# A change to a kernel

A Trainium2 kernel in raw Bass. Each change is traced through the code before it is run; then its result is given, and at the end why.

## The inputs

From the reference program:

~~~python
D_MODEL = 1024
BATCH = 1
SEQ = 256
DEPTH = 1
MIX_WIDTH = D_MODEL
S5_WIDTH = D_MODEL // 4
S5_GROUP_DIM = 16
S5_GROUPS = S5_WIDTH // S5_GROUP_DIM
S5_STATE = 64
SSD_INNER = MIX_WIDTH - S5_WIDTH
SSD_HEAD_DIM = 64
SSD_HEADS = SSD_INNER // SSD_HEAD_DIM
SSD_GROUPS = 4
SSD_HPG = SSD_HEADS // SSD_GROUPS
SSD_STATE = 128
SSD_CONV = 4
SSD_CHUNK = 128
SSD_CONV_DIM = SSD_INNER + 2 * SSD_GROUPS * SSD_STATE
IN_COLS = S5_WIDTH + SSD_INNER + SSD_CONV_DIM + SSD_HEADS
MEM_LEN = 256
XA_HEADS = 4
XA_HEAD_DIM = D_MODEL // XA_HEADS
D_FF = 256 * ((8 * D_MODEL // 3 + 255) // 256)
FFN_CONV = 3
NORM_EPS = 1e-6
DEPTH_2 = 2
N_MIXERS = 3
ROPE_THETA = 500000.0
BLOCK = 128
NEG_INF = -1e30
SWA_HEADS = 16
SWA_KV_HEADS = 4
SWA_HEAD_DIM = D_MODEL // SWA_HEADS
SWA_GROUP = SWA_HEADS // SWA_KV_HEADS
SWA_WINDOW = 128
SWA_ROT = SWA_HEAD_DIM // 4
RWKV_HEAD_DIM = 64
RWKV_HEADS = D_MODEL // RWKV_HEAD_DIM
RWKV_DECAY_LORA = 64
RWKV_A_LORA = 64
RWKV_GATE_LORA = 160
def setup_inputs(seed=0):
    out = dict(first_inputs(seed))
    for name, value in second_inputs(seed + 1).items():
        if name != "x":
            out[name + "_2"] = value
    return out
def setup_inputs(seed=0):
    import zlib
    import numpy as np
    out = dict(_drawn_inputs(seed))
    spreads = {}
    factors = {'s5_lambda_re': 200.0,
     's5_lambda_im': 3.067,
     's5_log_dt': 3.193,
     's5_b_re': 4.183,
     's5_b_im': 4.206,
     's5_c_re': 4.318,
     's5_c_im': 4.279,
     'ssd_conv_b': 3.603,
     'ssd_d': 4.634,
     'ssd_norm_w': 2.705,
     'xa_norm_w': 8.0,
     'mem_norm_w': 8.0,
     'ffn_norm_w': 3.228,
     'ffn_conv_b': 8.0,
     'swa_q_gain_2': 7.111,
     'swa_k_gain_2': 7.47,
     'swa_sinks_2': 8.0,
     'rwkv_w1_2': 4.171,
     'rwkv_w2_2': 4.148,
     'rwkv_lnx_b_2': 24.393,
     'ffn_conv_b_2': 3.328,
     'rwkv_lnx_w_2': 3.202}
    for name, (base, spread) in spreads.items():
        noise = np.random.default_rng([zlib.crc32(name.encode()), seed]).standard_normal(out[name].shape)
        drawn = base * np.exp(spread * noise) if base else spread * noise
        out[name] = __import__('jax').numpy.asarray(drawn.astype(out[name].dtype))
    for name, factor in factors.items():
        out[name] = (out[name] * factor).astype(out[name].dtype)
    return out
~~~

## The kernel

This version passes the check below. Parts that the changes do not touch are left out, as marked.

~~~python
import math
from contextlib import ExitStack
import concourse.bass as bass
import numpy as np
from concourse import mybir
D = 1024
T = 256
P = 128
TT = T // P
KB = D // P
S5_W, S5_TILES = 256, 8
INNER, HEADS, GROUPS = 768, 12, 4
# ... lines 13 to 15 left out
FB = 22
# ... lines 17 to 23 left out
RING = 3
CHUNKS = [("w_in", 6), ("xa_k", 2), ("xa_v", 2), ("w_out", 2), ("xa_q", 2), ("xa_o", 2),
          ("up0", 11), ("down0", 6), ("qkv", 3), ("swa_o", 2), ("up1", 11), ("down1", 6),
          ("rw_k_a", 1), ("lora1", 1), ("lora2", 1), ("rw_k_b", 1), ("rw_r", 2), ("rw_v", 2), ("rw_o", 2),
          ("up2", 11), ("down2", 6)]
FIRST_CHUNK, _n = {}, 0
for _name, _count in CHUNKS:
    FIRST_CHUNK[_name] = _n
    _n += _count
N_CHUNKS = _n
BANKS = 8
LEVELS = 6
STEPS = [(0, 0), (1, 0), (0, 1), (1, 1)]
# ... lines 37 to 54 stand in the diff
    return G["s5_bu_a"] + j if j < 4 else G["s5_bu_b"] + j - 4
def memory_group(name, i):
# ... lines 57 to 61 left out
def norm_group(norm, tt):
    return G[f"tx_{norm}_" + "ab"[1 - tt if norm == "ffn2" else tt]]
def key_products(j, src, half_pair):
    half = half_pair // 2
    return [(f"ab{j}{src}{half}{pp}", 1, "pair") for pp in range(2)]
def levels_of(j, lv):
    out = []
    for h in HALVES:
        out += [(f"yl{j}{lv}{h}", 1, "pair"), (f"tt{j}{lv}{h}", 1, "pair")] if lv else []
    return out + [(f"tl{j}{lv}{h}", 1, "pair") for h in HALVES]
def tail_groups(j, piece):
    return [(f"{piece}{j}{h}", 1, "pair" if piece[0] == "u" else 6 + h) for h in HALVES]
GATE_AT = {(3, 4): 1, (3, 5): 0}
TAIL_AT = {0: "xs", 1: "u1", 2: "x2", 3: "u2", 4: "ys", 5: "ss"}
def core_pieces(j, lv):
# ... lines 77 to 81 left out
    if (j, lv) in KEYS_AT:
        out += [("bk%d%d" % KEYS_AT[j, lv], 1, "pair")]
    if lv >= 4 and j + 1 < len(STEPS):
        out += key_products(j + 1, 0, 2 * (lv - 4))
    if (j, lv) in GATE_AT:
        out += [("gate%d" % GATE_AT[j, lv], 1, "pair")]
    if (j, lv) == (0, 2):
        out += [("tx_bonus", 1, 7)]
    if (j, lv) == (3, 5):
        out += [("ty1", 1, "pair")]
    return out
def _groups():
    out = [("tx_mix", 4), ("xbc", 7), ("tx_mem", 4), ("u", 1), ("dt", 1), ("s5_bu_a", 4, 0, 1, 2, 3), ("z", 4, 4, 5, 6, 7),
# ... lines 95 to 111 stand in the diff
    for j in range(len(STEPS)):
        for lv in range(LEVELS):
            out += levels_of(j, lv)
            out += core_pieces(j, lv)
        out += [(f"tf{j}{h}", 1, "pair") for h in HALVES]
# ... lines 117 to 123 stand in the diff
    first, bank_of, earlier, read_at = {}, [], [], []
# ... lines 125 to 135 stand in the diff
                banks = [kind[i]]
            reads[banks[0]] += 1
            earlier.append(sorted({users[b] for b in banks if b in users}))
            read_at.append((banks[0], reads[banks[0]]))
            for b in banks:
                users[b] = len(bank_of)
            bank_of.append(banks[0])
    return first, bank_of, earlier, read_at
G, BANK_OF, EARLIER, READ_AT = place_groups()
def chunk_last_group():
    last = {}
    def put(name, ends):
        for i, e in enumerate(ends):
            last[FIRST_CHUNK[name] + i] = e
    x = G["xbc"]
    put("w_in", [x + 1, x + 3, x + 5, G["dt"], G["z"] + 1, G["z"] + 3])
    for name in ("xa_k", "xa_v"):
        put(name, [memory_group(name, 1), memory_group(name, 3)])
    for name in ("xa_q", "rw_v"):
        put(name, [G[name] + 1, G[name] + 3])
    put("rw_r", [rw_group("rw_r", 1), rw_group("rw_r", 3)])
    for name in ("rw_k_a", "rw_k_b"):
        put(name, [G[name] + 1])
    for name, n in (("w_out", 2), ("xa_o", 2), ("swa_o", 2), ("rw_o", 2), ("qkv", 3)):
# ... lines 160 to 166 stand in the diff
CHUNK_LAST = chunk_last_group()
LENT = {FIRST_CHUNK["rw_o"]: G["ys21"], FIRST_CHUNK["rw_o"] + 1: G["ys21"], FIRST_CHUNK["up2"]: G["u231"]}
COLS = [("mix_norm", 8), ("lam_re", 8), ("lam_im", 8), ("log_dt", 8), ("s5_d", 2),
        ("conv_w", 4 * CONVB), ("conv_b", CONVB), ("ssd_norm", XB), ("xa_norm", 8), ("mem_norm", 8),
        ("ffn_norm0", 8), ("ffn_norm1", 8), ("ffn_norm2", 8), ("tok_norm0", 8), ("tok_norm1", 8),
        ("fcw0", 3 * FB), ("fcb0", FB), ("fcw1", 6 * FB), ("fcb1", 2 * FB),
        ("fcw2", 6 * FB), ("fcb2", 2 * FB),
# ... lines 174 to 185 left out
N_ROWS = _n
# ... lines 187 to 206 left out
    for fb in range(KB):
# ... lines 208 to 251 left out
def lay_out(i):
# ... lines 253 to 298 left out
    rows = np.concatenate([i["ssd_dt_bias"][0], i["ssd_a_log"][0], i["ssd_d"][0],
# ... lines 300 to 333 left out
def build(nc, io):
    ctx = ExitStack()
    with ctx:
        def sb(name, n, dt=F32):
            return ctx.enter_context(nc.sbuf_tensor(name, [P, n], dt))
        def sem(name):
            return ctx.enter_context(nc.semaphore(name))
# ... lines 341 to 353 left out
        rows = sb("rows", N_ROWS)
        small = sb("small", 900)
        ARENA = 30720
        arena = sb("arena", ARENA)
# ... lines 358 to 375 left out
        def row(name, n, k=0):
            return rows[:, ROW[name] + k:ROW[name] + k + n]
        ident = c_("ident", P)
        psum_full = sem("psum_full")
        bank_read = [sem(f"bank{i}_read") for i in range(BANKS)]
        chunk_in = [sem(f"chunk_in{i}") for i in range(RING)]
        def bank_sem(n):
            return bank_read[BANK_OF[n]]
        def when_read(n):
            return bank_read[READ_AT[n][0]], READ_AT[n][1]
        in_x = [sem(f"in_x{tt}") for tt in range(TT)]
        first_columns_in = sem("first_columns_in")
        down_chunk_used = sem("down_chunk_used")
# ... lines 389 to 400 left out
        s5_gelu_in = sem("s5_gelu_in")
        y_gated = sem("y_gated")
# ... lines 403 to 408 stand in the diff
        y_centred = sem("y_centred")
        y_normalised = sem("y_normalised")
# ... lines 411 to 476 left out
        def b_(n, width=512):
            return bank[BANK_OF[n]][:, 0:width]
# ... lines 479 to 517 left out
        qT = qT.rearrange("p (k t) -> p k t", k=KB)
        oT = oT.rearrange("p (k t) -> p k t", k=KB)
# ... lines 520 to 525 stand in the diff
        qkv = qkv.rearrange("p (t d) -> p t d", t=TT)
        w_sq = w_sq.rearrange("p (t d) -> p t d", t=TT)
# ... lines 528 to 530 left out
        slot = [arena[:, 2048 * i:2048 * i + 2048] for i in range(15)]
# ... lines 532 to 534 left out
        r_AR5 = [arena[:, 4096 + 4096 * d:8192 + 4096 * d].rearrange("p (k i a t) -> p k i a t", k=KB, i=TT, a=2)
# ... lines 536 to 544 left out
        whole = [slice(0, P - 1), slice(P - 1, T)]
# ... lines 546 to 587 left out
        r_mid = [mx[:, 16 * d:16 * d + 16] for d in range(2)]
        r_bon = tiny(32)
# ... lines 590 to 595 stand in the diff
        @block.sync
        def _(sync):
            for tt in range(TT):
                sync.wait_ge(in_x[tt], 16)
            first, first_src = [ap.rearrange("p (k c) -> p k c", k=KB) for ap in (ring[:, 0, :], io["wall"][0, :, :])]
            sync.dma_start(first[:, :, 0:256], first_src[:, :, 0:256]).then_inc(first_columns_in, 16)
            sync.dma_start(first[:, :, 256:512], first_src[:, :, 256:512]).then_inc(chunk_in[0], 16)
            for n in range(1, N_CHUNKS):
                if n == RING:
                    sync.dma_start(memraw, io["mem_tok"].rearrange("p (t d) -> p t d", t=TT)).then_inc(in_mem, 16)
                if n == FIRST_CHUNK["rw_o"]:
                    sync.wait_ge(psum_full, G["ab2011"] + 1)
                    sync.dma_start(gate_w, io["wall"][FIRST_CHUNK["lora2"], :, 2 * D:4 * D]).then_inc(in_gate, 16)
                    sync.wait_ge(psum_full, G["ab3011"] + 1)
                    for i in range(2):
                        sync.dma_start(lnx[:, i * D:(i + 1) * D], io["wide"][1 + i:2 + i, :].to_broadcast([P, D])).then_inc(in_lnx, 16)
                if n >= RING:
                    before = n - RING
                    if n in LENT:
                        sync.wait_ge(psum_full, LENT[n] + 1)
                    elif CHUNK_LAST[before] is not None:
                        sync.wait_ge(psum_full, CHUNK_LAST[before] + 1)
                    else:
                        i, k = [(i, before - FIRST_CHUNK[f"down{i}"]) for i in range(3)
                                if 0 <= before - FIRST_CHUNK[f"down{i}"] < 5][0]
                        sync.wait_ge(down_chunk_used, 5 * i + k + 1)
                sync.dma_start(ring[:, n % RING, :], io["wall"][n, :, :]).then_inc(chunk_in[n % RING], 16)
        @block.scalar
        def _(act):
            steps = [0]
            def step(instruction):
                steps[0] += 1
                instruction.then_inc(act_step, 1)
            def settle():
                act.wait_ge(act_step, steps[0])
            A = nc.scalar.activation
            for tt in range(TT):
                act.dma_start(x[:, tt, :], io["x_tok"][:, tt * D:(tt + 1) * D]).then_inc(in_x[tt], 16)
            act.dma_start(cst[:, :], io["cst"]).then_inc(in_cst, 16)
            act.dma_start(prm[:, :], io["prm"]).then_inc(in_prm, 16)
            def square(k, tt, c, src, junk):
# ... lines 637 to 644 stand in the diff
                act.wait_ge(in_x[tt], 16)
                for c in range(2):
# ... lines 647 to 660 left out
            for i in range(7):
# ... lines 662 to 669 left out
                if i == 1:
                    for loaded, dst, src in ((in_rows, rows[:, :], io["rows"].to_broadcast([P, N_ROWS])),
# ... lines 672 to 682 left out
            A(uT, b_(G["u"]), ACT.Copy).then_inc(bank_sem(G["u"]), 1)
# ... lines 684 to 697 left out
            for i in range(2):
                act.wait_ge(psum_full, G["cb"] + i + 1)
                A(cb[:, i * 512:i * 512 + 512], b_(G["cb"] + i), ACT.Copy).then_inc(bank_sem(G["cb"] + i), 1)
            for q in range(3):
# ... lines 702 to 704 left out
                A(out, b_(n).rearrange("p (f t c) -> p f t c", f=2, t=TT), ACT.Copy).then_inc(bank_sem(n), 1)
            act.wait_ge(psum_full, G["b_tok"] + 1)
            A(btok, b_(G["b_tok"]), ACT.Copy).then_inc(bank_sem(G["b_tok"]), 1)
            def memory_values(i):
# ... lines 709 to 711 left out
                A(v_xa[:, tt, c * 512:c * 512 + 512], b_(n), ACT.Copy).then_inc(bank_sem(n), 1)
# ... lines 713 to 717 left out
            for i in range(4):
                n = memory_group("xa_k", i)
                act.wait_ge(psum_full, n + 1)
                A(kT[:, 2 * i:2 * i + 2, :], b3(n, 2, T), ACT.Copy).then_inc(bank_sem(n), 1)
# ... lines 722 to 725 left out
            for q in range(2):
                n = G["state"] + q
                act.wait_ge(psum_full, n + 1)
                A(prevT[:, 384 * q:384 * q + 384], b_(n, 384), ACT.Copy).then_inc(bank_sem(n), 1)
# ... lines 730 to 746 left out
            for i in range(4):
                n = G["xa_q"] + i
                act.wait_ge(psum_full, n + 1)
                A(qT[:, 2 * i:2 * i + 2, :], b3(n, 2, T), ACT.Copy).then_inc(bank_sem(n), 1)
# ... lines 751 to 758 left out
            for h in range(XA_H):
                n = G[f"xa_t{h}"]
                act.wait_ge(psum_full, n + 1)
                A(pT_xa[:, (h % 2) * 512:(h % 2) * 512 + 512], b_(n), ACT.Copy).then_inc(bank_sem(n), 1)
                n = G[f"xa_ov{h}"]
                act.wait_ge(psum_full, n + 1)
                A(oT[:, 2 * h:2 * h + 2, :], b3(n, 2, T), ACT.Copy).then_inc(bank_sem(n), 1)
            for tt in range(TT):
                squares_of_x(3, tt, "xa_o")
            act.wait_ge(psum_full, norm_group("ffn0", 1) + 1 + 1)
            act.dma_start(fnw, io["wide"][0:1, :].to_broadcast([P, D])).then_inc(in_fnw, 16)
            act.dma_start(swc, io["swc"]).then_inc(in_swc, 16)
            def ffn(i, value_conv):
                for c in range(11):
# ... lines 773 to 775 left out
                    nb_ = FB if i == 0 else 2 * FB
                    act.wait_ge(psum_full, n + 1)
                    if c >= 2:
                        act.wait_ge(act_ready, at - 1)
                    for j in range(2):
                        fb = 2 * c + j
                        ins = A(f_acc[:, (c % 2) * 512 + j * T:][:, :T], b_(n)[:, j * T:(j + 1) * T], ACT.Identity,
                                scale=col(f"fcw{i}", tap * nb_ + fb), bias=col(f"fcb{i}", fb))
                    ins.then_inc(gate_tap, 1)
                    if value_conv:
                        act.wait_ge(psum_full, n + 1 + 1)
                        for j in range(2):
                            fb = FB + 2 * c + j
                            ins = A(f_val[:, (c % 2) * 512 + j * T:][:, :T], b_(n + 1)[:, j * T:(j + 1) * T],
                                    ACT.Identity, scale=col(f"fcw{i}", tap * nb_ + fb), bias=col(f"fcb{i}", fb))
                        ins.then_inc(value_tap, 1)
# ... lines 792 to 797 stand in the diff
                for c in range(2):
                    square(5, tt, c, x, xn[:, tt, :])
            def qkv_out(tt, c):
                n = tile_group("qkv", tt, c)
                act.wait_ge(psum_full, n + 1)
                if c == 0:
                    A(qkv[:, tt, :].rearrange("p (m n) -> p m n", n=256)[:, 0:6:5, :], b3(n, 2, 256), ACT.Copy)
                    A(w_sq[:, tt, 0:256], b_(n, 256), ACT.Square).then_inc(bank_sem(n), 1)
                else:
                    at = slice(512 * c - 256, 512 * c + 256)
                    A(qkv[:, tt, at], b_(n), ACT.Copy)
# ... lines 809 to 826 left out
            def window_columns(u):
                n = G[f"sw_t{u}"]
                act.wait_ge(psum_full, n + 1)
                A(w_pT[:, (u % 4) * 1024:][:, :1024].rearrange("p (b n) -> p b n", b=2), pair_(n), ACT.Copy).then_inc(bank_sem(n), 1)
            def window_out(q):
                n = G[f"sw_ov{q}"]
                act.wait_ge(psum_full, n + 1)
                A(w_oT[:, 2 * q:2 * q + 2, :], b3(n, 2, T), ACT.Copy).then_inc(bank_sem(n), 1)
# ... lines 835 to 844 left out
            for tt in range(TT):
                squares_of_x(6, tt, "swa_o")
# ... lines 847 to 852 stand in the diff
                n = rw_group("rw_k", i)
                act.wait_ge(psum_full, n + 1)
                A(r_kT3[:, 2 * i:2 * i + 2, :], b3(n, 2, T), ACT.Copy)
# ... lines 856 to 879 left out
            def receptance_out(i):
                n = rw_group("rw_r", i)
                act.wait_ge(psum_full, n + 1)
                A(three(r_rT)[:, 2 * i:2 * i + 2, :], b3(n, 2, T), ACT.Copy).then_inc(bank_sem(n), 1)
            act.wait_ge(masks_made, 1)
            keys_out(0)
            for i in range(2):
                n = G["lora_w"] + i
                act.wait_ge(psum_full, n + 1)
                A(r_low[:, i * T:(i + 1) * T], b_(n, T), (ACT.Tanh, ACT.Copy)[i]).then_inc(bank_sem(n), 1)
# ... lines 890 to 912 left out
            for i in range(4):
# ... lines 914 to 916 left out
                A(r_vt[:, tt, c * 512:c * 512 + 512], b_(n), ACT.Copy).then_inc(bank_sem(n), 1)
            def evict_pair(dst, n):
                act.wait_ge(psum_full, n + 1)
                A(dst, quads_(n), ACT.Copy).then_inc(bank_sem(n), 1)
            def evict_turned(dst, n):
                act.wait_ge(psum_full, n + 1)
                A(dst, turned_(n), ACT.Copy).then_inc(bank_sem(n), 1)
# ... lines 924 to 927 left out
            def tail(j, piece):
                d = STEPS[j][0]
                for h in HALVES:
                    n = G[f"{piece}{j}{h}"]
                    act.wait_ge(psum_full, n + 1)
                    if piece[0] == "x":
                        A(Xb[h], b_(n), ACT.Copy).then_inc(bank_sem(n), 1)
                    else:
                        low = (piece == "u1") == (d == 0)
                        at = slice(0, HD) if low else slice(HD, P)
                        A(Ub[h][at].rearrange("p (b n) -> p b n", b=2), pair_(n)[at, :, 0:256], ACT.Copy).then_inc(bank_sem(n), 1)
            def y_tokens(tt):
                n = G[f"ty{tt}"]
                act.wait_ge(psum_full, n + 1)
                A(r_yt[:, tt, :].rearrange("p (b n) -> p b n", b=2), pair_(n), ACT.Copy).then_inc(bank_sem(n), 1)
            def y_columns(tt):
                for q in range(2):
                    n = G[f"tx_y{tt}"] + q
                    act.wait_ge(psum_full, n + 1)
                    A(r_oT[:, 4 * q:4 * q + 4, tt * P:(tt + 1) * P], b3(n, 4, P), ACT.Copy).then_inc(bank_sem(n), 1)
            for j in range(len(STEPS)):
                for lv in range(LEVELS):
# ... lines 950 to 952 left out
                    if (j, lv) in KEYS_AT:
# ... lines 954 to 958 left out
                        A(out, pair_(n).rearrange("p a (k c) -> p a k c", k=4), ACT.Copy).then_inc(bank_sem(n), 1)
                    if (j, lv) in GATE_AT:
# ... lines 961 to 963 left out
                        A(gate_t[:, tt * D:(tt + 1) * D].rearrange("p (b n) -> p b n", b=2), pair_(n), ACT.Copy).then_inc(bank_sem(n), 1)
# ... lines 965 to 968 left out
            for tt in (1, 0):
                act.wait_ge(y_centred, 2 - tt)
                A(gn_sq[:, tt * D:(tt + 1) * D], r_yt[:, tt, :], ACT.Square).then_inc(gn_square, 1)
# ... lines 972 to 975 left out
                if tt == 1:
                    y_tokens(0)
# ... lines 978 to 985 stand in the diff
            act.wait_ge(out_done, 16 * 2 * TT)
        @block.tensor
        def _(pe):
            mm = nc.tensor.matmul
            def free(n):
                for before in EARLIER[n]:
                    pe.wait_ge(*when_read(before))
            def chunk(name, i=0):
                n = FIRST_CHUNK[name] + i
                pe.wait_ge(chunk_in[n % RING], 16 * (n // RING + 1))
                return w(name, i)
# ... lines 997 to 1021 left out
            def features_after_norm(k, norm, name, xT):
                wc = chunk(name)
                order = (1, 0) if norm == "ffn2" else (0, 1)
                for tt in order:
                    if tt == order[1]:
                        norm_transposes(k, tt, norm_group(norm, tt), xn)
                    for q in range(2):
                        pe.wait_ge(*when_read(norm_group(norm, tt) + q))
# ... lines 1030 to 1190 left out
                    n = tile_group("w_out", tt, c)
# ... lines 1192 to 1203 left out
            for h in range(XA_H):
                n = G[f"xa_s{h}"]
                free(n)
                pe.wait_ge(*when_read(G["xa_q"] + h))
# ... lines 1208 to 1229 left out
            tokens_to_norm("xa_o", oT, 3, "ffn0")
            def ffn(i, k, after):
                features_after_norm(k, f"ffn{i}", f"up{i}", h_mid)
                for c in range(1, 11):
                    wc = chunk(f"up{i}", c)
# ... lines 1235 to 1263 stand in the diff
            def turn_heads(n, c0):
                free(n)
# ... lines 1266 to 1270 left out
            def last_heads(blocks):
                n, wc = tile_group("qkv", 1, 2), chunk("qkv", 2)
# ... lines 1273 to 1278 left out
            for q in range(2):
                pe.wait_ge(*when_read(norm_group("swa", 0) + q))
            for c in (0, 1):
                heads_of_tile(0, c)
            norm_transposes(5, 1, norm_group("swa", 1), xn)
            for q in range(2):
                pe.wait_ge(*when_read(norm_group("swa", 1) + q))
# ... lines 1286 to 1450 left out
            def tile_of(j):
                d, order = STEPS[j]
# ... lines 1453 to 1473 left out
            def turn(n, blocks_):
# ... lines 1475 to 1513 left out
            def x_start(j, h):
                d, order = STEPS[j]
# ... lines 1516 to 1531 left out
            def block_solve(j, h, piece):
                first = STEPS[j][0]
# ... lines 1534 to 1545 left out
            def x_finish(j, h):
                first = STEPS[j][0]
# ... lines 1548 to 1557 left out
            def y_out(j, h):
                d, order = STEPS[j]
# ... lines 1560 to 1678 left out
        def _(dve):
            steps = [0]
            def step(instruction):
                steps[0] += 1
                instruction.then_inc(dve_step, 1)
            def settle():
                dve.wait_ge(dve_step, steps[0])
# ... lines 1686 to 1689 left out
            def do(instruction):
                step(instruction)
                settle()
# ... lines 1693 to 1700 left out
            def residual(name, tt):
                for c in range(2):
                    n = tile_group(name, tt, c)
# ... lines 1704 to 1709 stand in the diff
                    normalise(k, tt, x, xn)
                    transposed(tt, norm_group(norm, tt), h_mid, gain)
# ... lines 1712 to 1728 left out
            halves = [col("conv_w", 0, 4 * CONVB), col("conv_b", 0, CONVB), col("fcw0", 0, 3 * FB), col("fcb0", 0, FB),
                      col("w0", 0, 16)]
            for i in (1, 2):
                halves += [col(f"fcw{i}", t * 2 * FB, FB) for t in range(3)] + [col(f"fcb{i}", 0, FB)]
# ... lines 1733 to 1805 left out
            stt(wi, wi, -1.0, t0, ALU.mult, ALU.subtract).then_inc(s5_cw, 1)
# ... lines 1807 to 1821 left out
            for j in range(S5_TILES):
# ... lines 1823 to 1845 left out
                if j == 6:
# ... lines 1847 to 1850 left out
                    tt_(dec, acs[:, 24:48], acs[:, 0:24], ALU.subtract).then_inc(acs_sub, 1)
# ... lines 1852 to 1952 left out
            def ffn(i):
                nb_ = FB if i == 0 else 2 * FB
                shifts = [(1, 1), (2, 0)] if i == 0 else [(1, 0), (-1, 2)]
                def taps(n, acc, first_fb):
                    for m, (s, tap) in enumerate(shifts):
# ... lines 1958 to 1964 left out
                        if m == 0:
                            settle()
                    ins.then_inc(bank_sem(n), 1)
                def finish(c):
                    at = 11 * i + c
                    acc, th, val = (f[:, (c % 2) * 512:][:, :512] for f in (f_acc, f_th, f_val))
# ... lines 1971 to 1973 left out
                    out = actT[:, 2 * c:2 * c + 2, :].rearrange("p k t -> p (k t)")
                    if i == 0:
# ... lines 1976 to 1978 left out
                        dve.wait_ge(*when_read(n + 1))
                        V.tensor_copy(mx[:, 0:1], mhalf).then_inc(act_ready, 1)
# ... lines 1981 to 1986 stand in the diff
                    taps(n, f_acc[:, (c % 2) * 512:][:, :512], 2 * c)
                    if i:
                        dve.wait_ge(value_tap, 11 * (i - 1) + c + 1)
# ... lines 1990 to 2000 stand in the diff
                normalise(5, tt, x, xn)
                transposed(tt, norm_group("swa", tt), h_mid, "tok_norm0")
# ... lines 2003 to 2005 left out
            def head_norms(tt, h0, count):
                for c in ((0, 1) if h0 == 0 else (2,)):
                    dve.wait_ge(*when_read(tile_group("qkv", tt, c)))
                part, root = qss[:, 20 * tt + h0:][:, :count], qrs[:, 20 * tt + h0:][:, :count]
                do(V.tensor_reduce(part, h64b(w_sq[:, tt, HD * h0:][:, :HD * count]), AX, ALU.add))
                do(ts_(part, part, 1 / HD, EPS, ALU.mult, ALU.add))
                do(newton_root(root, part, qrt[:, 0:count]))
                qk = h64b(qkv[:, tt, HD * h0:][:, :HD * count])
# ... lines 2014 to 2017 left out
                do(tt_(qk[:, keys:count, 0:rot], qk[:, keys:count, 0:rot], tiled(row("q_gain", rot), count - keys), ALU.mult))
                x1, x2 = qk[:, :, 0:HALF_ROT], qk[:, :, HALF_ROT:rot]
                cos_ = tiled(swc[:, SWC["cos"] + tt * HALF_ROT:][:, :HALF_ROT], count)
                sin_ = tiled(swc[:, SWC["sin"] + tt * HALF_ROT:][:, :HALF_ROT], count)
                t = [w_rope[:, m * 160:][:, :HALF_ROT * count].rearrange("p (h c) -> p h c", h=count) for m in range(4)]
                for m, (a, b) in enumerate(((x1, cos_), (x2, sin_), (x2, cos_), (x1, sin_))):
                    step(tt_(t[m], a, b, ALU.mult))
                settle()
                step(tt_(x1, t[0], t[1], ALU.subtract))
# ... lines 2027 to 2033 left out
            def window_max(u):
# ... lines 2035 to 2041 left out
                tt_(dsk[:, at], nb[:, at], sink_neg[:, at], ALU.subtract).then_inc(sw_max, 1)
# ... lines 2043 to 2069 left out
            settle()
# ... lines 2071 to 2073 left out
            def difference(part):
                at, half = whole[part // 2], slice(4 * (part % 2), 4 * (part % 2) + 4)
                before, after = slice(at.start, at.stop), slice(at.start + 2, at.stop + 2)
                do(tt_(x_diff[:, half, at], hT[:, half, before], hT[:, half, after], ALU.add))
                stt(x_diff[:, half, at], x_diff[:, half, at], 0.5, h_mid[:, half, at], ALU.mult, ALU.subtract).then_inc(diff_ready, 1)
                dve.wait_ge(diff_ready, part + 1)
            def mix(k, dst, blocks, at=slice(0, T)):
                for kb in blocks:
                    ins = stt(dst[:, kb, at], x_diff[:, kb, at], col("mu", 8 * k + kb), h_mid[:, kb, at], ALU.mult, ALU.add)
# ... lines 2083 to 2096 stand in the diff
            transposed(1, norm_group("rw", 1), h_mid, "tok_norm1")
            for q in range(2):
                dve.wait_ge(*when_read(norm_group("rw", 1) + q))
# ... lines 2100 to 2116 left out
            settle()
# ... lines 2118 to 2127 left out
            for d in range(2):
# ... lines 2129 to 2136 left out
                tt_(flat, flat, spread(r_mid[d], P), ALU.subtract).then_inc(cum_done, 1)
# ... lines 2138 to 2146 left out
            def decayed_keys(d):
# ... lines 2148 to 2152 left out
                before = 1 if d else -1
# ... lines 2154 to 2222 left out
            def y_sum(j, h):
                d, order = STEPS[j]
# ... lines 2225 to 2254 left out
            def group_norm(tt):
# ... lines 2256 to 2262 left out
                tt_(y16, y16, spread(mean, HD), ALU.subtract).then_inc(y_centred, 1)
# ... lines 2264 to 2273 left out
            dve.wait_ge(masks_made, 1)
# ... lines 2275 to 2308 left out
                y_sum(3, h)
            group_norm(0)
# ... lines 2311 to 2317 stand in the diff
            def step(instruction):
                steps[0] += 1
                instruction.then_inc(pool_step, 1)
            def settle():
                pool.wait_ge(pool_step, steps[0])
            g = nc.gpsimd
            def do(instruction):
                step(instruction)
                settle()
            def inverse_root(out, src, n, count, eps, name):
                do(g.tensor_scalar(src, src, 1 / count, eps, ALU.mult, ALU.add))
# ... lines 2329 to 2371 left out
            for j in range(S5_TILES):
# ... lines 2373 to 2380 left out
                m(Ei[:, j, :], sq1[:, T:2 * T], sq2[:, 0:T], ALU.subtract).then_inc(s5_h, 1)
# ... lines 2382 to 2389 left out
            g.tensor_copy(masks[:, :], masks_in).then_inc(masks_made, 1)
# ... lines 2391 to 2419 left out
def kernel(**inputs):
# ... lines 2421 to 2425 left out
    for name, a in arrays.items():
        io[name] = nc.dram_tensor(f"in_{name}", a.shape, mybir.dt.from_np(a.dtype), kind="ExternalInput").ap()
    io["y"] = nc.dram_tensor("out_y", (T, D), F32, kind="ExternalOutput").ap()
# ... lines 2429 to 2431 left out
~~~

## The check

Each version is built for the chip and then run in the instruction-level simulator with its race detector on. The run must end, and the outputs must be finite and agree with the reference within bounds. A version can fail by a data race, a semaphore race, a deadlock, NaN or inf, wrong values, a read of memory that it has not written, or a refusal by the build. The simulator fills memory that was never written with NaN and refuses most reads of bytes that still belong to an earlier tile.

## Change 1, to the kernel above

~~~diff
--- before.py
+++ after.py
@@ -37,18 +37,27 @@
 HALVES = (0, 1)
 SIDE = (slice(0, HD), slice(HD, P))
 KEYS_AT = {(0, 4): (0, 0), (0, 5): (0, 1), (2, 0): (1, 0), (2, 1): (1, 1)}
-def then_norm(name, first, norm):
-    return [(name + "_a", first), (f"tx_{norm}_a", 2), (name + "_b", 4 - first), (f"tx_{norm}_b", 2)]
+def then_norm(name, norm):
+    return [(name + "_a", 3), (f"tx_{norm}_a", 2), (name + "_b", 1), (f"tx_{norm}_b", 2)]
+DOWN_PRODUCTS = (1, 2, 6, 5, 3, 7, 4)
+def down_groups(name, norm=None):
+    out = [(name + "_first", 5, "turn", 0, 1, 2, 3, 4), (name + "_p7", 1, "turn", 5)]
+    out += [(f"tx_{norm}_a", 2, "turn", 7, 0)] if norm else []
+    return out + [(name + "_p4", 1, "turn", 6), (name + "_turned", 0, "turn")]
 QKV_ORDER = [(0, 0), (0, 1), (1, 0), (1, 1), (0, 2), (1, 2)]
 def tile_group(name, tt, c):
     if name == "qkv":
         n = QKV_ORDER.index((tt, c))
         return G["qkv_a"] + n if n < 2 else G["qkv_b"] + n - 2 if n < 5 else G["qkv_c"]
-    first = 2 if name[:4] == "down" else 3
+    if name[:4] == "down":
+        return G[name + "_first"] + (1, 4)[c] if tt == 0 else G[name + ("_p4", "_p7")[c]]
     if name == "rw_o":
         return (G["rw_o_c"], G["rw_o_b"])[c] if tt == 0 else G["rw_o_a"] + c
     at = 2 * tt + c
-    return G[name + "_a"] + at if at < first else G[name + "_b"] + at - first
+    return G[name + "_a"] + at if at < 3 else G[name + "_b"] + at - 3
+def product_group(name, product):
+    order = DOWN_PRODUCTS.index(product)
+    return G[name + "_first"] + order if order < 5 else G[f"{name}_p{product}"]
 def rw_group(name, i):
     return G[name + "_a"] + i if i < 2 else G[name + "_b"] + i - 2
 def s5_group(j):
@@ -95,17 +104,17 @@
            ("s5_bu_b", 4, 0, 1, 2, 3), ("cb", 2, 4, 5), ("x_tok", 3, 6, 7, 4), ("b_tok", 1, 5), ("xa_k_a", 2, 6, 7), ("acs", 1, 4),
            ("xa_k_b", 2, 5, 6), ("s5_y", 1), ("state", 2), ("row0", 4), ("xa_v_a", 1), ("s5_glu", 1), ("row1", 4), ("xa_v_b", 1),
            ("diag0", 2), ("diag1", 2), ("off", 2), ("xa_v_c", 2), ("tx_ssd", 3),
-           *then_norm("w_out", 3, "xa"), ("xa_q", 4)]
+           *then_norm("w_out", "xa"), ("xa_q", 4)]
     out += [(f"xa_s{h}", 1) for h in range(XA_H)]
     out += [x for h in range(XA_H) for x in ((f"xa_t{h}", 1), (f"xa_ov{h}", 1))]
-    out += then_norm("xa_o", 3, "ffn0") + [("up0", 22)] + then_norm("down0", 2, "swa")[:-1]
+    out += then_norm("xa_o", "ffn0") + [("up0", 22)] + down_groups("down0", "swa")
     out += [("qkv_a", 2, 0, 1), ("tx_swa_b", 2, 2, 3), ("qkv_b", 3, 4, 5, 7), ("k_tr", 1, 6), ("q_tr_a", 2, 2, 3)]
     out += [("sw_s0", 1, "pair0"), ("sw_s1", 1, "pair1"), ("qkv_c", 1, 6)]
     for u in range(8):
         out += [(f"sw_s{u + 2}", 1, f"pair{u % 2}")] * (u < 6) + [(f"sw_t{u}", 1, "pair2")] + [("q_tr_b", 2, 7, 6)] * (u == 1)
         out += [(f"sw_ov{u // 2 - 1}", 1, 6 + u // 2 % 2)] * (u > 0 and u % 2 == 0)
     out += [("sw_ov3", 1, 6)]
-    out += [("swa_o_a", 3, 0, 1, 7), ("tx_ffn1_a", 2, 2, 3), ("swa_o_b", 1, 4), ("tx_ffn1_b", 2, 5, 0), ("up1", 22), *then_norm("down1", 2, "rw"),
+    out += [("swa_o_a", 3, 0, 1, 7), ("tx_ffn1_a", 2, 2, 3), ("swa_o_b", 1, 4), ("tx_ffn1_b", 2, 5, 0), ("up1", 22), *down_groups("down1", "rw"), ("tx_rw_b", 2),
             ("rw_k_a", 2), ("lora_w", 1), ("lora_a", 1), ("wl", 8), ("lora_g", 1), ("rw_k_b", 2), ("al", 8), ("kk_ss", 1),
             ("rw_r_a", 2), ("kk_bc", 4), ("rw_r_b", 2), ("rw_v", 4), ("bonus", 1, 7)]
     out += key_products(0, 0, 0) + key_products(0, 0, 2)
@@ -117,7 +126,7 @@
     for piece in ("xs", "u1", "x2", "u2", "ys"):
         out += tail_groups(3, piece)
     out += [("tx_y1", 2), ("ty0", 1, "pair"), ("rw_o_a", 2), ("tx_y0", 2), ("rw_o_c", 1), ("tx_ffn2_a", 2), ("rw_o_b", 1), ("tx_ffn2_b", 2)]
-    out += [("up2", 22), ("down2_a", 2), ("down2_b", 2)]
+    out += [("up2", 22), *down_groups("down2")]
     return out
 FIXED_PAIRS = {f"pair{i}": [2 * i, 2 * i + 1] for i in range(3)}
 def place_groups():
@@ -125,11 +134,15 @@
     users, reads, single, pair = {}, [0] * BANKS, 0, 0
     for name, count, *kind in _groups():
         first[name] = len(bank_of)
+        if name[-7:] == "_turned":
+            single = (single + 6) % BANKS
         for i in range(count):
             if not kind:
                 banks, single = [single], (single + 1) % BANKS
             elif kind[0] == "pair":
                 banks, pair = [2 * pair, 2 * pair + 1], (pair + 1) % 3
+            elif kind[0] == "turn":
+                banks = [(single + kind[1 + i]) % BANKS]
             elif kind[0] in FIXED_PAIRS:
                 banks = FIXED_PAIRS[kind[0]]
             else:
@@ -160,7 +173,7 @@
         put(name, [tile_group(name, 0 if name == "rw_o" else 1, c) for c in range(n)])
     for i in range(3):
         put(f"up{i}", [G[f"up{i}"] + 2 * c + 1 for c in range(11)])
-        put(f"down{i}", [None] * 5 + [tile_group(f"down{i}", 1, 1)])
+        put(f"down{i}", [None] * 5 + [tile_group(f"down{i}", 0, 1)])
     put("lora1", [G["lora_g"]])
     put("lora2", [G["al"] + 7])
     return last
@@ -403,6 +416,9 @@
         ssd_sumsq = sem("ssd_sumsq")
         xa_max = sem("xa_max")
         act_ready = sem("act_ready")
+        act_sums = sem("act_sums")
+        weight_sums = sem("weight_sums")
+        first_product = sem("first_product")
         sw_max = sem("sw_max")
         masks_made = sem("masks_made")
         cum_done = sem("cum_done")
@@ -520,6 +536,12 @@
         actT, f_acc, f_th, f_val = carve(8192, FB * T, 2 * 512, 2 * 512, 2 * 512)
         actT = actT.rearrange("p (k t) -> p k t", k=FB)
         fnw = carve(0, D)[0]
+        a_pairs = actT.rearrange("p (g o) t -> p g o t", o=2)
+        a_sum = [arena[:, at:at + 512 * n].rearrange("p (m g t) -> p m g t", m=4, t=P) for at, n in ((5120, 6), (25088, 5))]
+        T12, T34 = [[arena[:, at:at + 2048].rearrange("p (m g n) -> p m g n", m=2, g=2) for at in ats]
+                    for ats in ((3072, 16896, 20992), (1024, 18944, 23040))]
+        p1 = f_acc[:, 0:512]
+        p5 = f_th[:, 0:512]
         swc = carve(29000, N_SWC)[0]
         qkv, w_sq, w_qT, w_kT, w_rope, w_p, w_pT, w_oT = carve(
             0, 3072, 2560, 2048, 512, 640, 8 * 512, 8 * 512, 2048)
@@ -590,6 +612,10 @@
         ka_h, ka_1 = tiny(8), tiny(8)
         gn_s, gn_m, gn_q = tiny(32), tiny(32), tiny(32)
         sink_neg = gn_q
+        def act_sum(m, pair):
+            return a_sum[pair // 6][:, m - 1, pair % 6, :]
+        def weight_sum(m, pair):
+            return (T12, T34)[(m - 1) // 2][pair // 2 % 3][:, (m - 1) % 2, pair % 2, :]
         def w(name, i=0):
             return ring[:, (FIRST_CHUNK[name] + i) % RING, :]
         block = ctx.enter_context(nc.Block())
@@ -637,8 +663,12 @@
                 n = 4 * k + 2 * tt + c
                 at = slice(512 * c, 512 * c + 512)
                 A(junk[:, at], src[:, tt, at], ACT.Square, scale=1 / 32, accum_out=ss[:, n:n + 1]).then_inc(sumsq, 1)
+            def copy_first_product(i):
+                n = product_group(f"down{i}", 1)
+                act.wait_ge(psum_full, n + 1)
+                A(p1, b_(n), ACT.Copy).then_inc(first_product, 1)
             def squares_of_x(k, tt, name):
-                for c in range(2):
+                for c in ((1, 0) if name[:4] == "down" and tt else (0, 1)):
                     act.wait_ge(*when_read(tile_group(name, tt, c)))
                     square(k, tt, c, x, xn[:, tt, :])
             for tt in range(TT):
@@ -792,6 +822,7 @@
                     act.wait_ge(*when_read(n))
                     A(f_th[:, (c % 2) * 512:][:, :512], f_acc[:, (c % 2) * 512:][:, :512], ACT.Tanh).then_inc(gate_tanh, 1)
             ffn(0, False)
+            copy_first_product(0)
             for tt in range(TT):
                 squares_of_x(4, tt, "down0")
                 act.wait_ge(x_final_norm, tt + 1)
@@ -847,6 +878,7 @@
             act.dma_start(back, io["back"]).then_inc(in_back, 16)
             act.dma_start(masks_in, io["masks"]).then_inc(in_masks, 16)
             ffn(1, True)
+            copy_first_product(1)
             for tt in range(TT):
                 squares_of_x(7, tt, "down1")
             def keys_out(i):
@@ -978,8 +1010,9 @@
             for tt in (1, 0):
                 squares_of_x(8, tt, "rw_o")
             ffn(2, True)
-            for tt in range(TT):
-                for c in range(2):
+            copy_first_product(2)
+            for tt in range(TT):
+                for c in ((1, 0) if tt else (0, 1)):
                     act.wait_ge(*when_read(tile_group("down2", tt, c)))
                     at = slice(512 * c, 512 * c + 512)
                     act.dma_start(io["y"][tt * P:(tt + 1) * P, at], x[:, tt, at]).then_inc(out_done, 16)
@@ -1235,29 +1268,42 @@
                     for j in range(2):
                         features(G[f"up{i}"] + 2 * c + j, wc, (256 * j, 256 * j + P), h_mid)
                 name = f"down{i}"
-                def down(fb, tt):
-                    wc = chunk(name, fb // 4)
-                    for c in range(2):
-                        ins = mm(b_(tile_group(name, tt, c)), lhsT=actT[:, fb, tt * P:(tt + 1) * P],
-                                 rhs=wc[:, (fb % 4) * D + c * 512:][:, :512], start=fb == 0, stop=fb == FB - 1)
-                        if fb == FB - 1:
-                            ins.then_inc(psum_full, 1)
-                    if fb % 4 == 3 and tt == 1:
+                def product(m, pair):
+                    even, odd = [[actT[:, 2 * pair + k, tt * P:(tt + 1) * P] for tt in range(TT)] for k in range(2)]
+                    wc = w(name, pair // 2)
+                    rows = [[wc[:, (2 * (pair % 2) + k) * D + 512 * c:][:, :512] for c in range(2)] for k in range(2)]
+                    a, b = {1: (even[0], rows[0][0]), 2: (odd[0], rows[1][0]), 3: (act_sum(4, pair), rows[1][1]),
+                            4: (odd[1], weight_sum(4, pair)), 5: (act_sum(1, pair), weight_sum(1, pair)),
+                            6: (act_sum(2, pair), weight_sum(2, pair)), 7: (act_sum(3, pair), weight_sum(3, pair))}[m]
+                    n = product_group(name, m)
+                    if pair == 0:
+                        free(n)
+                    ins = mm(b_(n), lhsT=a, rhs=b, start=pair == 0, stop=pair == FB // 2 - 1)
+                    if pair == FB // 2 - 1:
+                        ins.then_inc(psum_full, 1)
+                    return ins
+                for pair in range(FB // 2):
+                    if pair % 2 == 0:
+                        chunk(name, pair // 2)
+                    pe.wait_ge(act_ready, 11 * i + pair + 1)
+                    product(1, pair)
+                    product(2, pair)
+                    pe.wait_ge(act_sums, 6 * i + pair // 2 + 1)
+                    pe.wait_ge(weight_sums, 6 * i + pair // 2 + 1)
+                    product(6, pair)
+                    product(5, pair)
+                    ins = product(3, pair)
+                    if pair < 6:
+                        product(7, pair)
+                        ins = product(4, pair)
+                    if pair % 2:
                         ins.then_inc(down_chunk_used, 1)
-                for tt in range(TT):
-                    for c in range(2):
-                        free(tile_group(name, tt, c))
-                for fb in range(16):
-                    pe.wait_ge(act_ready, 11 * i + fb // 2 + 1)
-                    for tt in range(TT):
-                        down(fb, tt)
-                for fb in range(16, FB):
-                    pe.wait_ge(act_ready, 11 * i + fb // 2 + 1)
-                    down(fb, 0)
-                for fb in range(16, FB):
-                    if fb == 20 and after:
+                for pair in range(6, FB // 2):
+                    product(7, pair)
+                for pair in range(6, FB // 2):
+                    if pair == 9 and after:
                         norm_transposes(after[0], 0, norm_group(after[1], 0), xn)
-                    down(fb, 1)
+                    product(4, pair)
             ffn(0, 3, (5, "swa"))
             def heads_of_tile(tt, c):
                 tokens(tile_group("qkv", tt, c), chunk("qkv", c), 0, 512, h_mid, tt)
@@ -1704,6 +1750,39 @@
                     dve.wait_ge(psum_full, n + 1)
                     part = x[:, tt, c * 512:(c + 1) * 512]
                     tt_(part, part, b_(n), ALU.add).then_inc(bank_sem(n), 1)
+            def down_first(i):
+                name, x11, x12 = f"down{i}", x[:, 0, 0:512], x[:, 0, 512:D]
+                x21, x22 = x[:, 1, 0:512], x[:, 1, 512:D]
+                n = {m: product_group(name, m) for m in DOWN_PRODUCTS}
+                dve.wait_ge(first_product, i + 1)
+                step(tt_(x11, x11, p1, ALU.add))
+                dve.wait_ge(psum_full, n[2] + 1)
+                settle()
+                tt_(x11, x11, b_(n[2]), ALU.add).then_inc(bank_sem(n[2]), 1)
+                dve.wait_ge(psum_full, n[6] + 1)
+                tt_(p1, p1, b_(n[6]), ALU.add).then_inc(bank_sem(n[6]), 1)
+                dve.wait_ge(psum_full, n[5] + 1)
+                dve.wait_ge(*when_read(n[6]))
+                tt_(p5, p1, b_(n[5]), ALU.add).then_inc(bank_sem(n[5]), 1)
+                dve.wait_ge(*when_read(n[5]))
+                tt_(x12, x12, p5, ALU.add).then_inc(bank_sem(n[1]), 1)
+                dve.wait_ge(psum_full, n[3] + 1)
+                dve.wait_ge(*when_read(n[1]))
+                tt_(x12, x12, b_(n[3]), ALU.add).then_inc(bank_sem(n[3]), 1)
+                step(tt_(x21, x21, p1, ALU.add))
+                step(tt_(x22, x22, p5, ALU.add))
+            def down_second(i):
+                name, x21, x22 = f"down{i}", x[:, 1, 0:512], x[:, 1, 512:D]
+                n7, n4 = product_group(name, 7), product_group(name, 4)
+                dve.wait_ge(psum_full, n7 + 1)
+                settle()
+                step(tt_(x21, x21, b_(n7), ALU.add))
+                tt_(x22, x22, b_(n7), ALU.add).then_inc(bank_sem(n7), 1)
+                dve.wait_ge(psum_full, n4 + 1)
+                settle()
+                tt_(x21, x21, b_(n4), ALU.add).then_inc(bank_sem(n4), 1)
+            def down_part(i, tt):
+                (down_first, down_second)[tt](i)
             def residual_and_norm(name, k, norm, gain):
                 for tt in ((1, 0) if norm == "ffn2" else (0, 1)):
                     residual(name, tt)
@@ -1981,6 +2060,30 @@
                     else:
                         dve.wait_ge(*when_read(n + 1))
                         tt_(out, th, val, ALU.mult).then_inc(act_ready, 1)
+                def sums_of_act(g):
+                    pairs = slice(2 * g, min(2 * g + 2, FB // 2))
+                    dve.wait_ge(act_ready, 11 * i + pairs.stop)
+                    a11, a12, a21, a22 = [a_pairs[:, pairs, k, tt * P:(tt + 1) * P] for tt in range(TT) for k in range(2)]
+                    at = slice(pairs.start % 6, pairs.start % 6 + pairs.stop - pairs.start)
+                    s1, s2, s3, s4 = [a_sum[g // 3][:, m, at, :] for m in range(4)]
+                    step(tt_(s1, a21, a22, ALU.add))
+                    step(tt_(s3, a11, a21, ALU.subtract))
+                    settle()
+                    do(tt_(s2, s1, a11, ALU.subtract))
+                    tt_(s4, a12, s2, ALU.subtract).then_inc(act_sums, 1)
+                def sums_of_weights(g):
+                    n, count = FIRST_CHUNK[f"down{i}"] + g, 2 if g < 5 else 1
+                    dve.wait_ge(chunk_in[n % RING], 16 * (n // RING + 1))
+                    if g >= 3:
+                        dve.wait_ge(down_chunk_used, 5 * i + g - 3 + 1)
+                    rows = w(f"down{i}", g).rearrange("p (g o n) -> p g o n", g=2, o=2)[:, 0:count, :, :]
+                    b11, b12, b21, b22 = [rows[:, :, k, 512 * c:512 * c + 512] for k in range(2) for c in range(2)]
+                    t1, t2, t3, t4 = [t[g % 3][:, m, 0:count, :] for t in (T12, T34) for m in range(2)]
+                    step(tt_(t1, b12, b11, ALU.subtract))
+                    step(tt_(t3, b22, b12, ALU.subtract))
+                    settle()
+                    do(tt_(t2, b22, t1, ALU.subtract))
+                    tt_(t4, b21, t2, ALU.subtract).then_inc(weight_sums, 1)
                 for c in range(11):
                     n = G[f"up{i}"] + 2 * c
                     dve.wait_ge(gate_tap, 11 * i + c + 1)
@@ -1990,11 +2093,19 @@
                         taps(n + 1, f_val[:, (c % 2) * 512:][:, :512], FB + 2 * c)
                     if c:
                         finish(c - 1)
+                    if c and c % 2 == 0:
+                        sums_of_act(c // 2 - 1)
+                if i == 1:
+                    dve.wait_ge(masks_made, 1)
+                sums_of_weights(0)
                 finish(10)
+                sums_of_act(5)
+                for g in range(1, 6):
+                    sums_of_weights(g)
             ffn(0)
             dve.wait_ge(in_fnw, 16)
             for tt in range(TT):
-                residual("down0", tt)
+                down_part(0, tt)
                 dve.wait_ge(rstd_ready, RSTD_AT[4, tt])
                 stt(x[:, tt, :], x[:, tt, :], rstd[:, 8 + tt:9 + tt], fnw, ALU.mult, ALU.mult).then_inc(x_final_norm, 1)
                 dve.wait_ge(x_final_norm, tt + 1)
@@ -2083,14 +2194,14 @@
                 ins.then_inc(x_mixed, 1)
             def mixed_keys(part):
                 mix(2, x_k, range(4 * (part % 2), 4 * (part % 2) + 4), whole[part // 2])
-            residual("down1", 0)
+            down_first(1)
             normalise(7, 0, x, xn)
             transposed(0, norm_group("rw", 0), h_mid, "tok_norm1")
             for q in range(2):
                 dve.wait_ge(*when_read(norm_group("rw", 0) + q))
             difference(0)
             mixed_keys(0)
-            residual("down1", 1)
+            down_second(1)
             difference(1)
             normalise(7, 1, x, xn)
             mixed_keys(1)
@@ -2311,7 +2422,7 @@
             residual_and_norm("rw_o", 8, "ffn2", "ffn_norm2")
             ffn(2)
             for tt in range(TT):
-                residual("down2", tt)
+                down_part(2, tt)
         @block.gpsimd
         def _(pool):
             steps = [0]
~~~

### Trace

1. Hunks in order.
   - Group tables: each `down{i}` gets seven product groups (`_first` ×5, `_p7`, `_p4`) with kind `"turn"`, and `_turned` moves `single`. `tile_group`, `product_group` and `CHUNK_LAST` of the last down chunk follow.
   - Three semaphores: `act_sums`, `weight_sums`, `first_product`.
   - Arena views `a_sum`, `T12`, `T34`, `p1`, `p5`.
   - ACT: `copy_first_product`, and the c order reversed for tile 1.
   - PE: `down` becomes `product`.
   - DVE: `down_first`, `down_second`, `sums_of_act`, `sums_of_weights`, and a `masks_made` wait.

2. Is the algebra right? The list for `a11..a22` runs tt outer, k inner: a11 = even/tt0, a12 = odd/tt0, a21 = even/tt1, a22 = odd/tt1. The weights run k outer, c inner: b12 = even/c1, b21 = odd/c0.
   - S1=a21+a22, S2=S1-a11, S3=a11-a21, S4=a12-S2.
   - T1=b12-b11, T2=b22-T1, T3=b22-b12, T4=b21-T2.
   - Products: P1=a11b11, P2=a12b21, P3=S4b22, P4=a22T4, P5=S1T1, P6=S2T2, P7=S3T3.
   - The exact results are C11=P1+P2, C12=P1+P6+P5+P3, C21=P1+P6+P7+P4 (T4 has the flipped sign) and C22=P1+P6+P5+P7.

   In `down_first`, x11 gets p1 and P2. Then p1 becomes P1+P6 and p5 = p1+P5. x12 gets p5 and P3, x21 gets p1, x22 gets p5. `down_second` adds P7 to both and P4 to x21. All four match.

3. Slots of the sums. g=3 covers pairs 6,7 and writes `a_sum[1]` indices 0,1. g=5 covers pair 10 and writes index 4 of 5. `act_sum(m,10)` reads `a_sum[1]`, index 4. The weight slot is `pair // 2 % 3`: pair 10 gives slot 2, which is g=5%3=2. These agree.

4. Arena ranges, in elements. T34[0] 1024–3072, T12[0] 3072–5120, a_sum[0] 5120–8192, actT 8192–13824, f_acc to 14848, f_th to 15872, f_val to 16896. After that T12[1] to 18944, T34[1] to 20992, T12[2] to 23040, T34[2] to 25088, a_sum[1] to 27648. `fnw` ends at 1024 and `swc` starts at 29000. None of these ranges overlaps another, and all lie below 30720.

5. Can DVE overwrite T while PE reads it? g=3 reuses slot 0 and waits `down_chunk_used` ≥ 5i+1. PE increments that at pair 1 on `ins = product(4, pair)`, the last of pair 1's seven products. MATMULs complete in program order by the Trainium skill's TensorE page, so slot 0 is free. g=4 and g=5 wait 2 and 3, met at pairs 3 and 5. For pairs 7 and 9 the increment sits on product 3; the delayed P7 and P4 use T, a_sum and actT, not the ring. The ring reload is therefore safe against PE. DVE's ring reads are covered because PE waited for `weight_sums` before that increment. There are five increments per ffn, as `5 * i` expects.

6. Last down chunk: `CHUNK_LAST` is now `tile_group(.,0,1)`, the P3 group. Its stop at pair 10 follows P1, P2 and the weight-sum wait 6i+6, so every reader of the chunk is finished.

7. `psum_full` order. At pair 10 the stops come as 1, 2, 6, 5, 3, then P7. The tail loop runs P4 for pairs 6–8, the two transpose groups before pair 9, then P4's stop. The group list is P1,P2,P6,P5,P3,P7,tx,tx,P4. Same order; for `down2` the tx entries are absent on both sides.

8. Banks. Counting unkinded groups brings `single` to 2 before up0 and to 0 after its 22. down0: P1..P3 on 0–4, P7 on 5, tx on 7 and 0, P4 on 6, then `single`=6. up0's c=10 used 6 and 7. P4's `free` at pair 0 needs bank 6 read by `taps` of c=10, which DVE issues before `sums_of_weights(0)`. No circle there. Up1 runs from 6 and ends with `single`=4: down1 has P1 4, P2 5, P6 6, P5 7, P3 0, P7 1, tx 3,4, P4 2; `tx_rw_b` takes 2,3 and waits for P4's read through `EARLIER`. The old lists also advanced by 6, then 2, so later banks are unchanged.

9. Who reports P1's bank as read? ACT's copy increments `first_product` only. `tt_(x12, x12, p5...).then_inc(bank_sem(n[1]), 1)` gives the one bank increment, and DVE waited for `first_product` before it. The tx group that takes P1's bank is then ordered behind the ACT read. One increment per group holds for P2, P6, P5, P3, P7 and P4 too.

10. DVE read-after-write without a wait is unsafe by the Vector page, so each chain is checked. x11: step, `settle`, add. p1 += P6, wait `when_read(n[6])`, p5. Then wait n[5], x12; wait n[1], x12 += P3. x21 and x22 are stepped, and `down_second` settles before P7. The second `settle` covers x21 before P4. In the sums, `settle` and `do` separate S1→S2→S4 and T1→T2→T4; the final increment comes after S3 and T3 have settled.

11. Reuse of f_acc and f_th. ACT writes p1 after P1's stop, for which PE waited `act_ready` 11i+11, the end of `finish(10)`; the buffer of c=10 is the same half. p5 is written by DVE after its own read of th. Some lines of `finish` are left out, but its output increment is the last link.

12. Readers of x. Tile 0 squares wait P2 and P3. Tile 1 takes c=1 first on P7, then c=0 on P4, each after the final write of that half. The output DMAs use the same waits.

13. Deadlock at pair 0? PE waits `act_sums` 1 (issued at c=2) and `weight_sums` 1, which DVE issues after all taps. Those need only the up products, already issued by PE. `sums_of_weights(3)` needs pair 1, which needs only g=0 sums. For i=1, DVE also waits `masks_made`; Pool issues that copy at top level, its mask DMA is sent before `ffn(1)`, but Pool's order around it is left out. Should Pool reach it only after norm 7, this would hang; the printed lines do not show that.

14. Does rwkv preparation overwrite T while late P4 products run? `difference(0)` and `mixed_keys(0)` can overlap P4 of pairs 9 and 10, which read T34[1], T34[2] and actT. The homes of `x_diff`, `x_k`, `h_mid`, `masks_in` and `back` are left out, so this stays open. After down0, `qkv` is written only once a later PE group has completed, so that reuse is ordered.

15. Legality and precision. PE reads the arena tiles; each DVE add takes at most one PSUM input. Extra rounding from the sums and from p1 is moderate against a residual stream; the bounds are not printed.

16. Weighing: no printed line yields a fault. The riskiest new access is DVE's rewrite of T slots for g≥3, closed by `dve.wait_ge(down_chunk_used, 5 * i + g - 3 + 1)`. Residual risk lies in the unseen arena places of step 14 and Pool's order of step 13. The forecast is a pass.

Verdict before the run: it passes the check (chance of passing: 77 in 100).

### Result

The version passed the check. It also gave the right result on a Trainium2 chip.

## Why change 1 passed

A near version deadlocked:

~~~text
DeadlockException: Deadlock detected!
simulate(): machine quiescent with 41 timeline(s) still parked — deadlock:
  core 0 I-124: parked on SemWait { wait: SyncWait { sync_type: semaphore, id: 115, ant_name: Some("down_chunk_used"), wait_mode: sem_ge_imm, wait_value: Some(6), wait_reg: None }, receive_overhead_ns: 0 }
  core 0 I-2715: parked on SemWait { wait: SyncWait { sync_type: semaphore, id: 111, ant_name: Some("chunk_in2"), wait_mode: sem_ge_imm, wait_value: Some(192), wait_reg: None }, receive_overhead_ns: 12 }
[cut]
~~~

From that version to this one:

~~~diff
--- before.py
+++ after.py
@@ -174,5 +174,5 @@
     for i in range(3):
         put(f"up{i}", [G[f"up{i}"] + 2 * c + 1 for c in range(11)])
-        put(f"down{i}", [None] * 6)
+        put(f"down{i}", [None] * 5 + [tile_group(f"down{i}", 0, 1)])
     put("lora1", [G["lora_g"]])
     put("lora2", [G["al"] + 7])
@@ -644,6 +644,6 @@
                     else:
                         i, k = [(i, before - FIRST_CHUNK[f"down{i}"]) for i in range(3)
-                                if 0 <= before - FIRST_CHUNK[f"down{i}"] < 6][0]
-                        sync.wait_ge(down_chunk_used, 6 * i + k + 1)
+                                if 0 <= before - FIRST_CHUNK[f"down{i}"] < 5][0]
+                        sync.wait_ge(down_chunk_used, 5 * i + k + 1)
                 sync.dma_start(ring[:, n % RING, :], io["wall"][n, :, :]).then_inc(chunk_in[n % RING], 16)
         @block.scalar
@@ -2076,5 +2076,5 @@
                     dve.wait_ge(chunk_in[n % RING], 16 * (n // RING + 1))
                     if g >= 3:
-                        dve.wait_ge(down_chunk_used, 6 * i + g - 3 + 1)
+                        dve.wait_ge(down_chunk_used, 5 * i + g - 3 + 1)
                     rows = w(f"down{i}", g).rearrange("p (g o n) -> p g o n", g=2, o=2)[:, 0:count, :, :]
                     b11, b12, b21, b22 = [rows[:, :, k, 512 * c:512 * c + 512] for k in range(2) for c in range(2)]
~~~

The easiest place to break is the count that frees ring chunks and T slots. PE increments `down_chunk_used` only under `if pair % 2:`, so pairs 1, 3, 5, 7 and 9 give five increments per ffn. Pair 10, alone in the sixth chunk, gives none. That chunk is released instead by `[None] * 5 + [tile_group(f"down{i}", 0, 1)]`: `psum_full` of the product 3 group, whose stop at pair 10 follows products 1 and 2 and the wait for `weight_sums` 6i+6. PE and DVE have then both finished reading it.

The near version used `[None] * 6` and waits of `6 * i + k + 1`. For `down0`'s sixth chunk (number 32) k is 5, so the sync queue waits for 6 before it loads chunk 35, the third of `qkv`, into slot 2. After ffn 0 the count is 5. PE needs chunk 35 at 16*(35//3+1) = 192 on `chunk_in2`. Both values stand in the message; the sixth increment could come only from ffn 1, beyond that wait. The message gives no engines for the ids, so tying I-124 to the sync queue and I-2715 to PE is likely, by those values.

The deciding rule is arithmetic in the code: no wait may exceed the increments that can come without anything beyond that wait. DVE's reuse of T slots uses the same five-count through `5 * i + g - 3 + 1`.

The trace in hindsight. The forecast was right. Steps 5 and 6 decided it: five increments per ffn, g=3, 4, 5 met at pairs 1, 3, 5, and the last chunk released by the product 3 group. Recounting the bank positions of step 8 (2 before up0, 0 after, 4 before down1), the arena ranges of step 4 and the stop order of step 7 gives the same numbers. Steps 11, 13 and 14 rested partly on left-out lines. The pass settles, for the simulator, that Pool reaches `masks_made` in time and that no race was detected with the late product 4 matmuls. The separate chip run gave the right result; why those left-out places are ordered remains unprinted.

To carry over. When a loop over chunks becomes a loop over pairs with an odd total, count the increments that the last, half-filled chunk gives, and check every wait multiplier and the release of that chunk against the count.
